# A change to a kernel

A Trainium2 kernel in raw Bass. Each change is traced through the code before it is run; then its result is given, and at the end why.

## The inputs

From the reference program:

~~~python
D_MODEL = 1024
BATCH = 1
SEQ = 512
DEPTH = 2
CHUNK = 64
N_MIXERS = 2
EPS = 1e-6
RET_HEADS = 4
RET_QK_DIM = D_MODEL // RET_HEADS
RET_V_DIM = 2 * D_MODEL // RET_HEADS
RET_QK_WIDTH = RET_HEADS * RET_QK_DIM
RET_WIDTH = RET_HEADS * RET_V_DIM
ROPE_BASE = 10000.0
ATT_HEADS = 16
ATT_HEAD_DIM = 2 * D_MODEL // ATT_HEADS
ATT_WIDTH = ATT_HEADS * ATT_HEAD_DIM
LEFT_CHUNKS = 8
BAND = (LEFT_CHUNKS + 1) * CHUNK
MAX_REL = 2 * CHUNK
N_RET_LAYERS = (DEPTH + 1) // 2
N_ATT_LAYERS = DEPTH // 2
DEPTH_2 = 1
D_MIX = 1024
GDN_HEADS = 4
GDN_HEAD_DIM = 128
GDN_WIDTH = 512
GDN_CONV = 4
GDN_CHUNK = 64
DSA_HEADS = 4
DSA_HEAD_DIM = 64
DSA_WIDTH = 256
DSA_Q_RANK = 256
DSA_KV_RANK = 128
IDX_HEADS = 4
IDX_DIM = 64
DSA_TOPK_MAX = 256
Q_BLOCK = 128
CONV_CH = 256
CONV_WIDTH = 31
MEM_LEN = 256
XA_HEADS = 4
XA_HEAD_DIM = 128
XA_WIDTH = 512
D_FF = 4 * D_MODEL
N_IN = 3 * GDN_WIDTH + GDN_WIDTH + 2 * GDN_HEADS + DSA_Q_RANK + DSA_KV_RANK + IDX_DIM + IDX_HEADS + 2 * CONV_CH
def setup_inputs(seed=0):
    out = dict(first_inputs(seed))
    for name, value in second_inputs(seed + 1).items():
        if name != "x":
            out[name + "_2"] = value
    return out
def setup_inputs(seed=0):
    import zlib
    import numpy as np
    out = dict(_drawn_inputs(seed))
    spreads = {}
    factors = {'att_q_g': 6.611,
     'att_k_g': 7.118,
     'norm_mix_2': 3.734,
     'gdn_norm_2': 8.0,
     'dsa_q_norm_2': 8.0,
     'dsa_k_norm_2': 8.0,
     'conv_dw_b_2': 6.028,
     'conv_ln_g_2': 28.724,
     'conv_ln_b_2': 22.474,
     'norm_mem_2': 8.0,
     'norm_cross_2': 8.0,
     'xa_q_norm_2': 8.0,
     'xa_k_norm_2': 8.0,
     'norm_mlp_2': 12.751}
    for name, (base, spread) in spreads.items():
        noise = np.random.default_rng([zlib.crc32(name.encode()), seed]).standard_normal(out[name].shape)
        drawn = base * np.exp(spread * noise) if base else spread * noise
        out[name] = __import__('jax').numpy.asarray(drawn.astype(out[name].dtype))
    for name, factor in factors.items():
        out[name] = (out[name] * factor).astype(out[name].dtype)
    return out
~~~

## The kernel

This version passes the check below. Parts that the changes do not touch are left out, as marked.

~~~python
from contextlib import ExitStack
import numpy as np
import concourse.bass as bass
from concourse import mybir
ALU = mybir.AluOpType
ACT = mybir.ActivationFunctionType
AX = mybir.AxisListType
F32 = mybir.dt.float32
F32R = mybir.dt.float32r
I32 = mybir.dt.int32
P = 128
D = 1024
S = 512
KT = D // P
NT = S // P
# ... lines 16 to 19 left out
AH, AD = 16, 128
# ... lines 21 to 42 left out
UNITS = [
    ("ret", RH * 12), ("ret_out", 16), ("att", AH // 2 * 8), ("att_out", 16),
# ... lines 45 to 64 left out
class Steps:
# ... lines 66 to 68 left out
    def done(self, name=None):
        self.count += 1
        if name is not None:
            self.marks[name] = (self.count, self.loop)
        return self.sem, 1
# ... lines 74 to 80 left out
    def at(self, name, i=None):
        value, loop = self.known.get(name, (1, None))
        if loop is None:
            return self.sem, value
        per, start, first = self.known["loop " + loop]
        return self.sem, (i - first) * per + value
    def last(self):
        if self.loop is None:
            return self.sem, self.count
        per, start, first = self.known.get("loop " + self.loop, (0, 0, 0))
        return self.sem, (self.i - self.first) * per + self.count
    def after(self, name, turns):
        value, loop = self.known.get(name, (1, None))
        per, start, first = self.known.get("loop " + str(loop), (0, 0, 0))
        return self.sem, (turns - 1) * per + value
def build(nc, ins, out, known):
    ctx = ExitStack()
    with ctx:
        def sb(name, shape, dt=F32, where=ctx):
            return where.enter_context(nc.sbuf_tensor(name, shape, dt))
        def sem(name):
            return ctx.enter_context(nc.semaphore(name))
# ... lines 103 to 133 left out
        acc = [ctx.enter_context(nc.psum_tensor(f"acc{b}", [P, S], F32)) for b in range(2)]
        sc = [ctx.enter_context(nc.psum_tensor(f"sc{b}", [P, S], F32)) for b in range(2)]
        ob = [ctx.enter_context(nc.psum_tensor(f"ob{b}", [P, S], F32)) for b in range(2)]
# ... lines 137 to 151 left out
        PE = Steps(sem("tensor_steps"), known.get("PE", {}))
        AC = Steps(sem("scalar_steps"), known.get("AC", {}))
        V = Steps(sem("vector_steps"), known.get("V", {}))
        G = Steps(sem("gpsimd_steps"), known.get("G", {}))
        VG = Steps(sem("gate_sums"), known.get("VG", {}))
        PA = Steps(sem("ada_products"), known.get("PA", {}))
# ... lines 158 to 160 left out
        def at(name, shape, offset, dt=F32):
            size = 4
            for n in shape[1:]:
                size *= n
            assert offset + size <= REGION, (name, offset + size)
            return nc.alloc_sbuf_tensor_at(name, shape, dt, offset=region + offset)
        KB = 1024
        Yh = at("Yh", [P, 16, S], 0, F32R)
        Yl = at("Yl", [P, 16, S], 32 * KB, F32R)
        W = 64 * KB
        ada_w0 = [at(f"ada_w0{n}", [P, KT, S], n * 16 * KB) for n in range(4)]
        ADA_PART = [(1, 0), (0, 0), (1, 4), (0, 4)]
        ada_g0 = at("ada_g0", [P, KT, D], 0)
        x_tok = at("x_tok", [P, NT, D], W)
        ada_accg = at("ada_accg", [P, D], W + 39 * KB)
        ada_acc1 = at("ada_acc1", [P, 3 * D], W)
        ada_w1 = at("ada_w1", [P, 2, 3 * D], W + 12 * KB)
        q_ = at("ret_q", [P, 2, S], W)
        k_ = at("ret_k", [P, 2, S], W + 4 * KB)
        v_ = at("ret_v", [P, NT, RV], W + 8 * KB)
        s_ = at("ret_gate", [P, 4, S], W + 16 * KB)
        t_ = at("ret_scores", [P, 10 * P], W + 24 * KB)
        tmp = at("ret_tmp", [P, 2, S], W + 29 * KB)
        dec = at("ret_decay", [P, S], W + 33 * KB)
        cos_ = at("cos", [P, S], W + 35 * KB)
        sin_ = at("sin", [P, S], W + 37 * KB)
        ang = at("ang", [P, S], W + 24 * KB)
        pos = at("pos", [P, S], W + 26 * KB, I32)
        o_ = [q_[:, 0, :], q_[:, 1, :], k_[:, 0, :], k_[:, 1, :]]
        aq = at("att_q", [P, 2, S], W)
        ak = at("att_k", [P, 2, S], W + 4 * KB)
# ... lines 192 to 198 stand in the diff
        ph = at("mix_first_high", [P, KT, S], W, F32R)
        pl = at("mix_first_low", [P, KT, S], W + 16 * KB, F32R)
        Mh = at("Mh", [P, KT, S], 0, F32R)
# ... lines 202 to 256 left out
        fsq = at("mlp_squares", [P, KT, S], W)
        fscale = at("mlp_scale", [P, S], W + 16 * KB)
# ... lines 259 to 284 left out
        KOFF = [0, 512, 896, 1152]
# ... lines 286 to 293 left out
        def product(e, bank, u, c, rhs_high, rhs_low, start=True, stop=True, k1=KT, inputs=None, late=None, hook=None):
            s = c % RING
            e.wait_ge(split_done, u + 1)
            for k in range(k1):
                if inputs is not None:
                    e.wait_ge(*V.at(f"{inputs}h{k}"))
                if late is not None and late[0] == k:
                    e.wait_ge(*late[1])
# ... lines 302 to 307 left out
                if hook is not None:
                    hook(k)
        def feat(e, bank, u, c, inputs=None):
# ... lines 311 to 331 left out
        def tok(e, u, c, tag, free, lh=hh, ll=hl, tiles=NT, between=None, banks=acc):
# ... lines 333 to 335 left out
            for t in range(tiles):
# ... lines 337 to 344 left out
                if t == tiles - 1:
# ... lines 346 to 404 left out
        def norm_vector(e, tag, g, bias=None, xin=None, normed=None, hhi=None, hlo=None, n=S):
            xin, normed, hhi, hlo = (xT, hn, hh, hl) if xin is None else (xin, normed, hhi, hlo)
            e.wait_ge(*PE.at(f"{tag}bc"))
            def rest(k):
                e.wait_ge(*AC.at(f"{tag}hi{k}"))
                x, high = normed[:, k, :], hhi[:, k, :].bitcast(F32)
                if bias is None:
                    e.tensor_tensor(hlo[:, k, :], x, high, ALU.subtract).then_inc(*V.done(f"{tag}h{k}"))
                else:
                    e.scalar_tensor_tensor(out=hlo[:, k, :], in0=x, scalar=bias(k), in1=high,
                                           op0=ALU.add, op1=ALU.subtract).then_inc(*V.done(f"{tag}h{k}"))
# ... lines 416 to 431 left out
        def out_squares(e, tag, turns, tiles, before=None):
            with e.Fori(0, turns) as i:
# ... lines 434 to 436 left out
                for b in range(tiles):
                    e.wait_ge(*V.at(f"{tag}x{b}", i))
                    e.activation(sq[:, b % 2, :].unsqueeze(1), xT[:, bass.ds(i * tiles + b, 1), :], ACT.Square)\
# ... lines 440 to 452 left out
        def flat_low(e, tag, j, g):
            e.wait_ge(*AC.at(f"{tag}hi{j}"))
            e.scalar_tensor_tensor(out=hl[:, j, :], in0=xT[:, j, :], scalar=sm(g, j, 1), in1=hh[:, j, :].bitcast(F32),
                                   op0=ALU.mult, op1=ALU.subtract).then_inc(*V.done(f"{tag}h{j}"))
        def out_tensor(e, tag, free, ready, gaps=None, between=None):
            c = U[tag]
            def turn(i):
                for half in range(2):
                    for b in range(2):
# ... lines 462 to 465 left out
                        product(e, ob[b], c + i * 4 + 2 * half + b, c + 2 * half + b,
                                lambda k: Yh[:, 8 * half + k, :], lambda k: Yl[:, 8 * half + k, :],
                                start=(half == 0), stop=(half == 1),
                                hook=None if between is None else lambda k: between(i, half, b, k))
# ... lines 470 to 498 left out
        def gate_sum(e, k):
            for half in range(2):
                c = slice(half * S, (half + 1) * S)
                x, o = ada_g0[:, k, c], sc[half][:, :] if k < KT - 1 else ada_accg[:, c]
                if k == 0:
                    step(e, e.tensor_scalar(o, x, cond[:, 0, 0:1], None, ALU.mult), VG)
                else:
                    step(e, e.scalar_tensor_tensor(out=o, in0=x, scalar=cond[:, 0, k:k + 1], in1=sc[half][:, :],
# ... lines 507 to 515 left out
        def _(e):
# ... lines 517 to 523 left out
            def load_ada0(n):
                part, k0 = ADA_PART[n]
                for j in range(KT // 2):
                    e.dma_start(ada_w0[n][:, 2 * j:2 * j + 2, :],
                                rows(ins["ada_w"][0], 2 * j, 2 * j + 2, part * D + k0 * P, S)).then_inc(ada_in[n][j], 16)
# ... lines 529 to 534 left out
            def load_ret(i, js):
                for j in js:
                    part, width, tile = columns_of[j]
                    c = U["ret"] + j
                    load(c + i * 12, c, i, rows(w, 0, KT, first[part] + i * width + tile * P))
# ... lines 540 to 557 left out
            with e.Fori(0, AH // 2) as i:
                for j in range(8):
                    c = U["att"] + j
                    load(c + i * 8, c, i, rows(w1, 0, KT, (j // 2) * AH * AD + (i * 2 + j % 2) * AD))
# ... lines 562 to 591 left out
        def _(e):
            def split(s, turn, k1=KT):
# ... lines 594 to 600 left out
                for k0 in range(0, k1, KT // 2):
                    low = e.tensor_tensor(wl[:, s, k0:k0 + KT // 2, :], raw[:, s, k0:k0 + KT // 2, :],
                                          wh[:, s, k0:k0 + KT // 2, :].bitcast(F32), ALU.subtract)
# ... lines 604 to 618 left out
            def split_low(u, half):
                s, k0 = u % RING, half * KT // 2
                e.wait_ge(high_done, u + 1)
                low = e.tensor_tensor(wl[:, s, k0:k0 + KT // 2, :], raw[:, s, k0:k0 + KT // 2, :],
                                      wh[:, s, k0:k0 + KT // 2, :].bitcast(F32), ALU.subtract)
# ... lines 624 to 644 left out
            def first_inverse(t):
                e.tensor_tensor(gTT[:, t, :, :], every(ident), gM0[t // 2][:, t % 2, :, :], ALU.subtract)\
# ... lines 647 to 672 left out
        def _(e):
# ... lines 674 to 692 left out
            def ada_rows(n):
                e.wait_ge(*PA.at(f"rows{n}"))
                e.wait_ge(*(PA.at(f"cols{n - 2}") if n >= 2 else AC.at(f"n0ss{NT - 1}")))
                e.activation(sq[:, n % 2, :], sc[n % 2][:, :], ACT.Copy).then_inc(*AC.done(f"rows{n}"))
# ... lines 697 to 711 left out
            with e.Fori(0, RH) as i:
# ... lines 713 to 732 left out
                for n in range(4):
# ... lines 734 to 736 left out
                    e.activation((dg if n == 0 else sc[n % 2])[:, :], ob[n % 2][:, :], ACT.Square)\
# ... lines 738 to 782 left out
                    e.wait_ge(*PE.at(f"{t}cols{j - 2}", i))
                e.activation(sq[:, j % 2, :], acc[j % 2][:, :], ACT.Square).then_inc(*AC.done(f"{t}sq{j}"))
                e.activation(dst, acc[j % 2][:, :], ACT.Copy,
                             scale=(qk_gain[:, 0:1] if j < 2 else 1.0)).then_inc(*AC.done(f"{t}qk{j}"))
# ... lines 787 to 794 stand in the diff
                    x = aS[:, h, QOFF[n]:QOFF[n] + (n + 1) * P]
                    r = h * 4 + n
                    e.activation(x, x, ACT.Exp, bias=amax[:, 0, r:r + 1], accum_out=amax[:, 1, r:r + 1])\
                     .then_inc(*AC.done(f"{t}exp{h}{n}"))
# ... lines 799 to 801 left out
                 .then_inc(*AC.done(f"{t}yh{h}"))
            def att_value(i, t, b):
                c = U["att"] + i * 8
# ... lines 805 to 812 stand in the diff
            e.wait_ge(*V.at("n1t0"))
            e.wait_ge(*V.at("mask"))
            for h in range(2):
# ... lines 816 to 824 left out
            with e.Fori(1, AH // 2) as i:
                AC.enter("att_scalar", i, 1)
                att_evict(i, "a", 0)
                att_turned(i, "a", 0, (0, 1))
# ... lines 829 to 831 left out
                att_turned(i, "a", 0, (2, 3))
                att_evict(i, "a", 2)
                att_turned(i, "a", 1, (0, 1))
                att_high(i - 1, i, "a", 0)
                att_evict(i, "a", 3)
                att_turned(i, "a", 1, (2, 3))
# ... lines 838 to 844 left out
                AC.leave(AH // 2 - 1)
            att_turned(0, "z", 0, (0, 1))
            att_exp(0, "z", 1)
            att_turned(0, "z", 0, (2, 3))
            att_high(AH // 2 - 1, 0, "z", 0)
            att_turned(0, "z", 1, range(NT))
            att_high(AH // 2 - 1, 0, "z", 1)
            e.wait_ge(bias_in[0], 32 * (AH // 2 + 1))
            e.wait_ge(bias_in[1], 32 * (AH // 2))
# ... lines 854 to 921 left out
            def dsa_relu(n):
                w_ = (n // DH + 2) * P
                e.wait_ge(*PE.at(f"d_idx{n}"))
                x = (sc + ob)[n % 4][:, 0:w_]
# ... lines 926 to 1026 left out
            def dsa_probs(g, h, part):
                if g:
                    e.wait_ge(*PE.at("d_o0"))
                e.wait_ge(*PE.at(f"d_pt{g}{h}{part}"))
                a = 0
                for n in range(*TURNED[part]):
                    w_ = (NT - n) * P
                    e.activation(dP[:, h, KOFF[n]:KOFF[n] + w_], bc[:, a:a + w_], ACT.Copy)\
                     .then_inc(*AC.done(f"d_ptc{g}{h}{part}"))
# ... lines 1036 to 1039 left out
            for n in range(SLOTS + 2):
# ... lines 1041 to 1045 left out
                if 1 <= n <= SLOTS:
# ... lines 1047 to 1049 left out
                    e.activation(gX[:, (n - 1) % 2, :, :], heads(sc[(n - 1) % 2]), ACT.Copy)\
# ... lines 1051 to 1074 left out
            for t in range(NT):
                e.wait_ge(*PE.at(f"g_vn{t}"))
                e.activation(gvn[:, t % 2, :, :], heads(sc[t % 2]), ACT.Copy).then_inc(*AC.done(f"g_vnc{t}"))
# ... lines 1078 to 1128 left out
            def cross_exp(h):
                e.wait_ge(*V.at(f"x_nm{h}"))
                for t in range(NT):
                    r = 4 * h + t
                    e.activation(xS[:, h, t, :], sc[t // 2][:, (t % 2) * MEM:(t % 2 + 1) * MEM], ACT.Exp,
# ... lines 1134 to 1186 left out
        def _(e):
# ... lines 1188 to 1200 left out
            def ada_rows(n):
                if n >= 2:
                    e.wait_ge(*AC.at(f"rows{n - 2}"))
                for k in range(KT):
# ... lines 1205 to 1207 left out
                    last = e.matmul(sc[n % 2][32 * g:32 * g + 32, :], cond[:, 0, k:k + 1].to_broadcast([P, 32]),
                                    ada_w0[n][:, k, :], start=(k < 4), stop=(k >= 4))
                last.then_inc(*PA.done(f"rows{n}"))
            def ada_turned(n):
                part, k0 = ADA_PART[n]
                c = part * KT + k0
# ... lines 1214 to 1249 left out
            def ret_head(i):
# ... lines 1251 to 1259 left out
                for n in range(NT):
                    if n >= 2:
                        e.wait_ge(*V.at(f"r_s{n - 2}", i))
                    for d in range(2):
                        last = e.matmul(sc[n % 2][:, 0:(NT - n) * P], k_[:, d, n * P:(n + 1) * P],
# ... lines 1265 to 1270 left out
                for n in range(4):
                    if n >= 2:
                        e.wait_ge(*AC.at(f"r_oc{n - 2}", i))
                    for t in range(NT):
                        last = e.matmul(ob[n % 2][:, t * P:S], v_[:, t, n * P:(n + 1) * P],
                                        t_[:, KOFF[t]:KOFF[t] + (NT - t) * P], start=(t == 0), stop=(t == NT - 1))
# ... lines 1277 to 1300 left out
            for n in range(0, KT, 2):
                for half in range(2):
                    for b in range(2):
# ... lines 1304 to 1312 left out
                        product(e, acc[b], u, u, lambda k: Yh[:, 8 * half + k, :], lambda k: Yl[:, 8 * half + k, :],
                                start=(half == 0), stop=(half == 1), hook=ada1_columns if last_unit else None)
# ... lines 1315 to 1319 left out
            for n in range(16, 24):
                last = e.matmul(sc[0][:, n:n + 1], ada_acc1[:, n * P:(n + 1) * P], ones[:, 0:1], start=True, stop=True)
            last.then_inc(*PE.done("ada1gate"))
            norm_spread(e, "n1")
            def att_scores(i, t, h, n):
# ... lines 1325 to 1331 left out
                e.matmul(sc[n % 2][:, 0:(n + 1) * P], aq[:, h, n * P:(n + 1) * P], ak[:, h, 0:(n + 1) * P],
                         start=True, stop=True).then_inc(*PE.done(f"{t}sc{h}{n}"))
            def att_turned(i, t, h, n):
                r = h * NT + n
# ... lines 1336 to 1344 stand in the diff
                last.then_inc(*PE.done(f"{t}pt{h}{n}"))
# ... lines 1346 to 1354 stand in the diff
                if n >= 2:
                    e.wait_ge(*V.at(f"{t}sum{n - 2}", i))
                turned_squares(e, sq[:, n % 2, :], (st, bc)[n % 2], f"{t}cols{n}")
            def att_qk(i, t, free, inputs=None):
# ... lines 1359 to 1367 left out
                for j in range(4):
# ... lines 1369 to 1372 left out
                    if t == "a":
                        if j == 0:
                            att_scores(i, t, 1, 2)
                            att_scores(i, t, 1, 3)
                            att_turned(i, t, 0, 0)
                            att_turned(i, t, 0, 1)
                        if j == 1:
                            att_turned(i, t, 0, 2)
                            att_turned(i, t, 0, 3)
                        if j == 2:
                            att_values(i, t, 0)
                            att_turned(i, t, 1, 0)
                            att_turned(i, t, 1, 1)
                        if j == 3:
                            att_turned(i, t, 1, 2)
                            att_turned(i, t, 1, 3)
            def att_vg(i, t):
# ... lines 1390 to 1392 left out
                def values_and_spread():
                    if t == "a":
                        att_values(i, t, 1)
                    e.wait_ge(*V.at(f"{t}root", i))
                    spread(e, f"{t}bc0", c0=8)
                tok(e, c + 4, U["att"] + 4, f"{t}v", [AC.at(f"{t}qk2", i), AC.at(f"{t}qk3", i)],
                    between={0: last_sums, 1: values_and_spread})
                e.wait_ge(*V.at(f"{t}k0", i))
# ... lines 1401 to 1411 stand in the diff
            att_qk(0, "p", lambda j: V.at(f"ret_outx{KT - 1}"), "n1")
            att_vg(0, "p")
            with e.Fori(1, AH // 2) as i:
# ... lines 1415 to 1417 left out
                PE.leave(AH // 2 - 1)
            def last_scores():
                att_scores(AH // 2, "z", 1, 2)
# ... lines 1421 to 1433 stand in the diff
                    for b in range(2):
                        if half == 0:
                            e.wait_ge(*(V.at(f"att_outx{n + b - 2}") if n else V.at(f"ag{b}", AH // 2 - 1)))
                        if n == 0 and b == 0:
                            e.wait_ge(*ready[half])
# ... lines 1439 to 1447 stand in the diff
                e.wait_ge(*AC.at(f"att_outsq{KT - 1}"))
                columns(e, sq[:, 1, :], 0, False, "last", f"nmcols{KT - 1}")
            def small_transposes():
# ... lines 1451 to 1493 left out
            def dsa_index(n):
# ... lines 1495 to 1502 left out
                e.matmul((sc + ob)[n % 4][:, 0:(t + 1) * P], dqi[r0:r0 + DD, h // 2, t * P:(t + 1) * P],
# ... lines 1504 to 1531 left out
            def gdn_grams(t):
# ... lines 1533 to 1538 left out
                for h in range(GH):
                    k = gqkv[:, 4 + h, t * P:(t + 1) * P]
                    last = e.matmul((sc + ob)[t][:, h * P:(h + 1) * P], k, k, start=True, stop=True)
                last.then_inc(*PE.done(f"g_kk{t}"))
            def gdn_products(t):
                e.wait_ge(*V.at(f"g_AT{t}"))
                e.wait_ge(*V.at("g_silu7"))
                for h in range(GH):
                    last = e.matmul((sc + ob)[t][:, h * P:(h + 1) * P], gqkv[:, 4 + h, t * P:(t + 1) * P],
# ... lines 1548 to 1563 left out
            for p in range(len(MIX)):
                u = U["mix"] + p
                if p == 0:
                    pair(e, u, u, "np", [V.at(f"att_outx{KT - 2 + b}") for b in range(2)], ph, pl,
# ... lines 1568 to 1570 left out
                if p >= 4:
# ... lines 1572 to 1576 left out
                    product(e, acc[p % 2], u, u, lambda k: hh[:, k, :], lambda k: hl[:, k, :],
                            hook=second_index if p == 11 else None)
# ... lines 1579 to 1624 left out
            def dsa_scores(g, h, part):
                r0 = h * DD
                i = g * 2 + h
                if part:
                    e.wait_ge(*V.at(f"d_s{i}{part - 1}"))
# ... lines 1630 to 1632 left out
                for n in range(*SCORES[part]):
# ... lines 1634 to 1636 left out
                last.then_inc(*PE.done(f"d_sc{i}{part}"))
            def dsa_transposes(g, h, part):
                e.wait_ge(*V.at(f"d_norm{g}{h}"))
                if part or h:
                    e.wait_ge(*AC.at(f"d_ptc{g}{h}{part - 1}" if part else f"d_ptc{g}02"))
# ... lines 1642 to 1644 left out
                for n in range(*TURNED[part]):
# ... lines 1646 to 1648 left out
                last.then_inc(*PE.done(f"d_pt{g}{h}{part}"))
            def dsa_values(g):
                e.wait_ge(*AC.at(f"d_ptc{g}12"))
                for n in range(NT):
                    for h in range(2):
                        last = e.matmul(bc[h * DD:(h + 1) * DD, n * P:S], dv[:, n, :],
                                        dP[:, h, KOFF[n]:KOFF[n] + (NT - n) * P], start=(n == 0), stop=(n == NT - 1))
# ... lines 1656 to 1662 left out
            def inverse_left(n):
# ... lines 1664 to 1666 left out
                for h in range(GH):
                    last = e.matmul(sc[n % 2][:, h * P:(h + 1) * P], gMT[:, n % 2, h, :], gT[:, n % 2, h, :],
# ... lines 1669 to 1696 left out
            def scan_values(t):
# ... lines 1698 to 1702 left out
                for h in range(GH):
                    last = e.matmul(sc[t % 2][:, h * P:(h + 1) * P], gTT[:, t, h, :], gvtok[:, t, h, :],
# ... lines 1705 to 1707 left out
            def scan_correction(t):
                e.wait_ge(*V.at(f"g_S{t - 1}"))
                e.wait_ge(*AC.at(f"g_wc{t}"))
                for h in range(GH):
                    last = e.matmul(sc[t % 2][:, h * P:(h + 1) * P], gwT[:, t, h, :], gst[(t - 1) % 2][:, h, :],
# ... lines 1713 to 1801 left out
            for t in range(NT):
# ... lines 1803 to 1805 left out
                spread(e, f"g_obc{t}", c0=4 * t, bank=sc[t % 2])
# ... lines 1807 to 1815 left out
            def out_flat(name, ready, k1, between=None, late=None):
                e.wait_ge(*ready)
                for j in range(KT):
                    if name == "mix_out" and j < 3:
                        mix_out_part(j, range(4))
                    else:
# ... lines 1822 to 1824 left out
                        product(e, bank, U[name] + j, U[name] + j, lambda k: Mh[:, k, :], lambda k: Ml[:, k, :], k1=k1,
                                late=late if j == 0 else None)
# ... lines 1827 to 1855 left out
            for h in range(XH):
                spread(e, f"x_bc{h}", 2, c0=16 + 2 * h, bank=(bc, ob[0], ob[1], sc[1])[h])
# ... lines 1858 to 1861 left out
            def cross_scores(h):
                if h == 0:
                    e.wait_ge(*V.at(f"x_kn{XH - 1}"))
                for n in range(2):
                    if h:
                        e.wait_ge(*AC.at(f"x_exp{h - 1}{2 * n + 1}"))
                    for t in range(2 * n, 2 * n + 2):
                        last = e.matmul(sc[n][:, (t % 2) * MEM:(t % 2 + 1) * MEM], xq[:, h, t * P:(t + 1) * P],
# ... lines 1870 to 1913 left out
            out_flat("xa_out", V.at("x_lo2"), 4, late=(3, V.at("x_lo3")))
# ... lines 1915 to 1944 left out
        def _(e):
# ... lines 1946 to 1968 left out
            for part in TURN_PARTS:
                step(e, e.scalar_tensor_tensor(out=ang[:, :], in0=tmp[:, 0, :], scalar=-part, in1=ang[:, :],
# ... lines 1971 to 1979 left out
            def ada_mod(n):
                part, k0 = ADA_PART[n]
                c = part * KT + k0
                e.wait_ge(*PA.at(f"cols{n}"))
                m = mod[:, 0, part, k0:k0 + 4]
                step(e, e.tensor_tensor(m, mod_bank[n][:, c:c + 4], sm("ada_b0", c, 4), ALU.add), V, f"mod0{n}")
                if part == 1:
# ... lines 1987 to 1991 left out
            def low(k):
                e.wait_ge(*AC.at(f"n0hi{k}"))
                e.scalar_tensor_tensor(out=hl[:, k, :], in0=hn[:, k, :], scalar=mod[:, 0, 0, k:k + 1],
                                       in1=hh[:, k, :].bitcast(F32), op0=ALU.add, op1=ALU.subtract)\
# ... lines 1996 to 2014 left out
            with e.Fori(0, RH) as i:
                V.enter("ret_vector", i)
                c = U["ret"] + i * 12
                for a, x in ((0, q_), (2, k_)):
# ... lines 2019 to 2025 left out
                    e.tensor_tensor(x1, x1, t2, ALU.subtract).then_inc(*V.done(f"r_rope{a}"))
                    step(e, e.tensor_tensor(x2, x2, t1, ALU.add), V, f"r_rope{a + 1}")
                e.wait_ge(decay_in, i * 16 + 16)
                for n in range(NT):
                    e.wait_ge(*PE.at(f"r_sc{n}", i))
                    e.tensor_tensor(t_[:, KOFF[n]:KOFF[n] + (NT - n) * P], sc[n % 2][:, 0:(NT - n) * P],
# ... lines 2032 to 2038 left out
                for n in range(1, 4):
                    e.wait_ge(*AC.at(f"r_sq{n}", i))
                    step(e, e.tensor_tensor(dg[:, :], dg[:, :], sc[n % 2][:, :], ALU.add), V, f"r_ss{n}")
# ... lines 2042 to 2048 left out
                def rest(n):
                    e.wait_ge(*AC.at(f"r_yh{n}", i))
                    e.tensor_tensor(Yl[:, bass.ds(i * 4 + n, 1), :], o_[n].unsqueeze(1),
                                    Yh[:, bass.ds(i * 4 + n, 1), :].bitcast(F32), ALU.subtract)\
# ... lines 2053 to 2107 left out
            step(e, e.tensor_tensor(mod[:, 1, 2, :], sc[0][:, 16:24], sm("ada_b1", 16, 8), ALU.add), V, "mod1gate")
            for h in range(2):
                e.memset(ab[0:CHUNK, h, S - CHUNK:S], NEG).then_inc(*V.done("mask"))
            def att_scores(i, t, h, n):
                x = aS[:, h, QOFF[n]:QOFF[n] + (n + 1) * P]
                r = h * 4 + n
                e.wait_ge(*PE.at(f"{t}sc{h}{n}", i))
                step(e, e.scalar_tensor_tensor(out=x, in0=sc[r % 2][:, 0:(n + 1) * P], scalar=rs[:, 0, r:r + 1],
# ... lines 2116 to 2129 left out
            def att_out_value(i, t, h):
                e.wait_ge(*PE.at(f"{t}o{h}", i))
                e.scalar_tensor_tensor(out=ay[:, h, :], in0=sc[h][:, :], scalar=0.5, in1=ag[:, h, :],
                                       op0=ALU.mult, op1=ALU.mult).then_inc(*V.done(f"{t}y{h}"))
            def att_low(pair, i, t, h):
                e.wait_ge(*AC.at(f"{t}yh{h}", i))
# ... lines 2136 to 2145 stand in the diff
                e.tensor_reduce(rs[:, 1, 4 * n:4 * n + 4], (st, bc)[n % 2][:, :].rearrange("p (t n) -> p t n", t=NT),
                                AX.X, ALU.add).then_inc(*V.done(f"{t}sum{n}"))
            def att_roots(i, t):
                e.wait_ge(*V.last())
                step(e, e.tensor_scalar(rs[:, 1, 0:16], rs[:, 1, 0:16], 1.0 / AD, EPS, ALU.mult, ALU.add), V)
                roots(e, 0, 16, f"{t}root")
                step(e, e.tensor_scalar(rs[:, 0, 0:8], rs[:, 0, 0:8], AD ** -0.5, None, ALU.mult), V)
# ... lines 2153 to 2157 left out
                e.scalar_tensor_tensor(out=ag[:, h, :], in0=ag[:, h, :], scalar=1.0, in1=acc[h][:, :],
                                       op0=ALU.add, op1=ALU.mult).then_inc(*V.done(f"{t}g{h}"))
            def att_second(i, t):
# ... lines 2161 to 2166 stand in the diff
                att_normalize(i, t, 0)
                att_gate(i, t, 1)
                e.wait_ge(bias_in[1], i * 32 + 32)
# ... lines 2170 to 2174 left out
            att_key(0, "p", 0)
            att_second(0, "p")
            with e.Fori(1, AH // 2) as i:
# ... lines 2178 to 2187 stand in the diff
                att_key(i, "a", 0)
                att_low(i - 1, i, "a", 1)
# ... lines 2190 to 2198 stand in the diff
                                       op0=ALU.mult, op1=ALU.add).then_inc(*V.done(f"att_outx{n}"))
            def att_out_sum(n):
                e.wait_ge(*AC.at(f"att_outsq{n}"))
# ... lines 2202 to 2206 left out
            def first_low(n):
                e.wait_ge(*AC.at(f"nphi{n}"))
                e.scalar_tensor_tensor(out=pl[:, n, :], in0=xT[:, n, :], scalar=sm("norm_mix", n, 1),
                                       in1=ph[:, n, :].bitcast(F32), op0=ALU.mult, op1=ALU.subtract).then_inc(*V.done(f"nph{n}"))
# ... lines 2211 to 2221 left out
            def mix_low(k):
                e.wait_ge(*AC.at(f"nmhi{k}"))
                e.tensor_tensor(hl[:, k, :], hn[:, k, :], hh[:, k, :].bitcast(F32), ALU.subtract).then_inc(*V.done(f"nmh{k}"))
# ... lines 2225 to 2246 left out
            def conv_input(j):
                e.wait_ge(*AC.at(f"mx{2 * j + 1}"))
                e.scalar_tensor_tensor(out=sc[j][:, :], in0=cg[:, j, :], scalar=1.0, in1=cy[:, j, :],
                                       op0=ALU.add, op1=ALU.mult).then_inc(*V.done(f"c_in{j}"))
            cw = SMALL["conv_dw"][0]
            def conv_tap(j, k):
                w_ = small[:, cw + j * CONVW + CONVW - 1 - k:cw + j * CONVW + CONVW - k]
                if k == 0:
                    e.wait_ge(*V.at(f"c_in{j}"))
                    e.tensor_scalar(co[:, j, :], sc[j][:, :], w_, None, ALU.mult).then_inc(*V.done(f"c_{k}{j}"))
                else:
                    e.wait_ge(*V.at(f"c_{k - 1}{j}"))
                    e.scalar_tensor_tensor(out=co[:, j, k:], in0=sc[j][:, 0:S - k], scalar=w_, in1=co[:, j, k:],
# ... lines 2260 to 2288 left out
            def index_sums(t):
                w_ = (t + 1) * P
                x = score[:, WOFF[t]:WOFF[t] + w_]
                for h in range(DH):
# ... lines 2293 to 2295 left out
                    if h == 0:
                        step(e, e.tensor_scalar(x, (sc + ob)[n % 4][:, 0:w_], wcol, None, ALU.mult), V, f"d_sum{n}")
                    else:
                        step(e, e.scalar_tensor_tensor(out=x, in0=(sc + ob)[n % 4][:, 0:w_], scalar=wcol, in1=x,
# ... lines 2300 to 2303 left out
            def keep_round(r):
# ... lines 2305 to 2309 left out
                for t in range(1, NT):
                    keys = slice(WOFF[t], WOFF[t] + (t + 1) * P)
# ... lines 2312 to 2314 left out
            def keep_mask(t):
                keys = slice(WOFF[t], WOFF[t] + (t + 1) * P)
# ... lines 2317 to 2323 left out
            def gdn_differences(t):
                e.wait_ge(*PE.at(f"g_D{t}"))
                e.wait_ge(*AC.at(f"g_eD{t}"))
                for h in range(GH):
                    r = 4 * t + h
                    e.scalar_tensor_tensor(out=gG[:, t, h, :], in0=ob[t % 2][:, h * P:(h + 1) * P],
                                           scalar=gc[:, 6, r:r + 1], in1=negsT[:, :], op0=ALU.subtract, op1=ALU.add)\
# ... lines 2331 to 2339 left out
            def centre():
                e.wait_ge(*PE.at("c_mbc"))
                for j in range(2):
                    e.tensor_tensor(co[:, j, :], co[:, j, :], bc[:, :], ALU.subtract).then_inc(*V.done(f"c_centered{j}"))
# ... lines 2344 to 2353 left out
            def conv_low():
                for j in range(2):
                    e.wait_ge(*AC.at(f"c_hi{j}"))
                    e.scalar_tensor_tensor(out=Ml[:, 6 + j, :], in0=co[:, j, :], scalar=0.5,
                                           in1=Mh[:, 6 + j, :].bitcast(F32), op0=ALU.mult, op1=ALU.subtract)\
# ... lines 2359 to 2383 left out
            step(e, e.tensor_tensor(gc[:, 8, :], bc[:, 16:32], gc[:, 6, :], ALU.subtract), V, "g_dld")
# ... lines 2385 to 2409 left out
            for t in range(NT):
                gdn_rows(t, "g_kk", sc + ob, gAT, "g_AT")
# ... lines 2412 to 2428 left out
            for t in (2, 3, 0, 1):
                gdn_rows(t, "g_kq", sc + ob, gQKT, "g_QKT")
            def dsa_scores(g, h, part):
                i = g * 2 + h
                e.wait_ge(*PE.at(f"d_sc{i}{part}"))
                if g:
                    e.wait_ge(*PE.at(f"d_pt0{h}{(1, 2, 2)[part]}"))
                a = 0
                for n in range(*SCORES[part]):
# ... lines 2438 to 2441 left out
                    e.scalar_tensor_tensor(out=x, in0=st[:, a:a + w_], scalar=dsc[:, col:col + 1], in1=m,
                                           op0=ALU.mult, op1=ALU.add).then_inc(*V.done(f"d_s{i}{part}"))
                    a += w_
                e.wait_ge(*V.last())
                for n in range(*SCORES[part]):
# ... lines 2447 to 2449 left out
                if part == 2:
# ... lines 2451 to 2461 left out
            def dsa_low(g):
                e.wait_ge(*AC.at(f"d_hi{g}"))
                e.tensor_tensor(Ml[:, 4 + g, :], bc[:, :], Mh[:, 4 + g, :].bitcast(F32), ALU.subtract)\
                 .then_inc(*V.done(f"d_lo{g}"))
            for n in range(SLOTS + 2):
                if n >= 2:
# ... lines 2468 to 2470 left out
                    e.tensor_tensor(x, x, half_columns(acc[m % 2][:, :], m, 1), ALU.subtract)\
# ... lines 2472 to 2517 left out
            def scaled(t):
                e.wait_ge(*PE.at(f"g_obc{t}"))
                e.scalar_tensor_tensor(out=goz[:, t, :, :], in0=goz[:, t, :, :], scalar=gc[:, 14, 0:1],
                                       in1=bank(sc[t % 2]), op0=ALU.mult, op1=ALU.mult).then_inc(*V.done(f"g_y{t}"))
            def low(t):
                e.wait_ge(*AC.at(f"g_hi{t}"))
                e.tensor_tensor(Ml[:, 0:GH, t * P:(t + 1) * P], goz[:, t, :, :],
                                Mh[:, 0:GH, t * P:(t + 1) * P].bitcast(F32), ALU.subtract).then_inc(*V.done(f"g_lo{t}"))
# ... lines 2526 to 2556 left out
            def memory_low(n):
                e.wait_ge(*AC.at(f"nkhi{n}"))
                k = slice(4 * n, 4 * n + 4)
                e.tensor_tensor(ml[:, k, :], mT[:, k, :], mh[:, k, :].bitcast(F32), ALU.subtract).then_inc(*V.done(f"nkh{n}"))
# ... lines 2561 to 2579 left out
            for h in range(XH):
                e.wait_ge(*PE.at(f"x_bc{h}"))
                e.tensor_tensor(xk[:, h, :], xk[:, h, :], (bc, ob[0], ob[1], sc[1])[h][:, 0:MEM], ALU.mult)\
# ... lines 2583 to 2595 left out
            def cross_maxima(h):
                for n in range(2):
                    r = 4 * h + 2 * n
                    e.wait_ge(*PE.at(f"x_sc{h}{n}"))
                    e.tensor_reduce(amax[:, 2, r:r + 2], sc[n][:, :].rearrange("p (t m) -> p t m", t=2), AX.X, ALU.max)\
# ... lines 2601 to 2739 left out
~~~

## The check

Each version is built for the chip and then run in the instruction-level simulator with its race detector on. The run must end, and the outputs must be finite and agree with the reference within bounds. A version can fail by a data race, a semaphore race, a deadlock, NaN or inf, wrong values, a read of memory that it has not written, or a refusal by the build. The simulator fills memory that was never written with NaN and refuses most reads of bytes that still belong to an earlier tile.

## Change 1, to the kernel above

~~~diff
--- before.py
+++ after.py
@@ -192,7 +192,11 @@
         av = at("att_v", [P, NT, 2 * AD], W + 8 * KB)
         ag = at("att_gate", [P, 2, S], W + 12 * KB)
         aS = at("att_scores", [P, 2, 10 * P], W + 16 * KB)
-        aP = at("att_probs_t", [P, 2, 10 * P], W + 26 * KB)
+        avh = at("att_v_high", [P, NT - 1, 2 * AD], W + 8 * KB, F32R)
+        avl = Yl[:, 14:16, :].rearrange("p h (t n) -> p h t n", t=NT)
+        aP = at("att_probs_t", [P, 10 * P], W + 26 * KB)
+        aPh = at("att_probs_high", [P, 9 * P], W + 26 * KB, F32R)
+        aPl = at("att_probs_low", [P, 9 * P], W + 31 * KB, F32R)
         ab = at("att_bias", [P, 2, S], W + 36 * KB)
         ay = at("att_y", [P, 2, S], W + 40 * KB)
         amax = sb("amax", [P, 3, 16])
@@ -787,8 +791,8 @@
             def att_turned(i, t, h, ns):
                 for n in ns:
                     e.wait_ge(*PE.at(f"{t}pt{h}{n}", i))
-                    e.activation(aP[:, h, KOFF[n]:KOFF[n] + (NT - n) * P], ob[n % 2][:, 0:(NT - n) * P],
-                                 ACT.Copy).then_inc(*AC.done(f"{t}pt{h}{n}"))
+                    e.activation((aP if n == NT - 1 else aPh)[:, KOFF[n]:KOFF[n] + (NT - n) * P],
+                                 ob[n % 2][:, 0:(NT - n) * P], ACT.Copy).then_inc(*AC.done(f"{t}pt{h}{n}"))
             def att_exp(i, t, h):
                 e.wait_ge(*V.at(f"{t}nm{h}", i))
                 for n in range(NT):
@@ -805,8 +809,12 @@
                 e.wait_ge(*(PE.at(f"{t}v", i) if b == 0 else (unit_used, c + 6)))
                 if t == "a" and b == 0:
                     e.wait_ge(*PE.at("ao1", i))
-                e.activation(av[:, 2 * b:2 * b + 2, :], acc[b][:, :].rearrange("p (t n) -> p t n", t=2),
-                             ACT.Copy).then_inc(*AC.done(f"{t}v{b}"))
+                if b == 0:
+                    e.activation(avh[:, 0:2, :], acc[0][:, :].rearrange("p (t n) -> p t n", t=2),
+                                 ACT.Copy).then_inc(*AC.done(f"{t}v0"))
+                else:
+                    e.activation(avh[:, 2, :], acc[1][:, 0:256], ACT.Copy).then_inc(*AC.done(f"{t}v2"))
+                    e.activation(av[:, 3, :], acc[1][:, 256:512], ACT.Copy).then_inc(*AC.done(f"{t}v1"))
             def att_gate(i, t, h):
                 e.wait_ge(unit_used, U["att"] + i * 8 + 7 + h)
                 e.activation(ag[:, h, :], acc[h][:, :], ACT.Tanh, scale=0.5).then_inc(*AC.done(f"{t}th{h}"))
@@ -1336,9 +1344,9 @@
                 if n == 0:
                     e.wait_ge(*(V.at(f"{t}norm1", i) if h else V.at("anorm0", i - 1)))
                 if r >= 2:
-                    e.wait_ge(*AC.at(f"{t}pt{(r - 2) // NT}{(r - 2) % NT}", i))
+                    e.wait_ge(*(AC.at(f"{t}pt03", i) if r == 5 else V.at(f"{t}pl{(r - 2) // NT}{(r - 2) % NT}", i)))
                 else:
-                    e.wait_ge(*AC.at(f"apt1{n + 2}", i - 1))
+                    e.wait_ge(*(AC.at("apt13", i - 1) if n else V.at("apl12", i - 1)))
                 for m in range(n, NT):
                     last = e.transpose(ob[n % 2][:, (m - n) * P:(m - n + 1) * P],
                                        aS[:, h, QOFF[m] + n * P:QOFF[m] + (n + 1) * P], ident)
@@ -1346,9 +1354,14 @@
             def att_values(i, t, h):
                 e.wait_ge(*V.at(f"{t}s1{h + 2}", i))
                 e.wait_ge(*AC.at(f"{t}pt{h}3", i))
-                for n in range(NT):
-                    last = e.matmul(sc[h][:, n * P:S], av[:, n, h * P:(h + 1) * P],
-                                    aP[:, h, KOFF[n]:KOFF[n] + (NT - n) * P], start=(n == 0), stop=(n == NT - 1))
+                e.wait_ge(*V.at(f"{t}pl{h}2", i))
+                for n in range(NT - 1):
+                    o, part = sc[h][:, n * P:S], slice(KOFF[n], KOFF[n] + (NT - n) * P)
+                    e.matmul(o, avh[:, n, h * P:(h + 1) * P], aPh[:, part], start=(n == 0), stop=False)
+                    e.matmul(o, avh[:, n, h * P:(h + 1) * P], aPl[:, part], start=False, stop=False)
+                    e.matmul(o, avl[:, h, n, :], aPh[:, part], start=False, stop=False)
+                last = e.matmul(sc[h][:, (NT - 1) * P:S], av[:, NT - 1, h * P:(h + 1) * P],
+                                aP[:, KOFF[NT - 1]:KOFF[NT - 1] + P], start=False, stop=True)
                 last.then_inc(*PE.done(f"{t}o{h}"))
             def att_squares(i, t, n):
                 e.wait_ge(*AC.at(f"{t}sq{n}", i))
@@ -1401,11 +1414,12 @@
                 spread(e, f"{t}bc1", c0=12)
                 att_scores(i, t, 0, 0)
                 att_scores(i, t, 0, 1)
-                e.wait_ge(*AC.at(f"{t}v0", i))
+                e.wait_ge(*V.at(f"{t}vl0", i))
                 feat(e, acc[0], c + 6, U["att"] + 6)
                 att_scores(i, t, 0, 2)
                 att_scores(i, t, 0, 3)
                 e.wait_ge(*AC.at(f"{t}v1", i))
+                e.wait_ge(*V.at(f"{t}vl1", i))
                 feat(e, acc[1], c + 7, U["att"] + 7)
                 att_scores(i, t, 1, 0)
                 att_scores(i, t, 1, 1)
@@ -1421,13 +1435,20 @@
                 att_scores(AH // 2, "z", 1, 3)
                 att_turned(AH // 2, "z", 0, 0)
                 att_turned(AH // 2, "z", 0, 1)
-            def last_values():
-                att_turned(AH // 2, "z", 0, 2)
-                att_turned(AH // 2, "z", 0, 3)
-                att_values(AH // 2, "z", 0)
-                for n in range(NT):
-                    att_turned(AH // 2, "z", 1, n)
-                att_values(AH // 2, "z", 1)
+            def last_turned(k):
+                if k == 1:
+                    att_turned(AH // 2, "z", 0, 2)
+                    att_turned(AH // 2, "z", 0, 3)
+                if k == 4:
+                    att_values(AH // 2, "z", 0)
+                    att_turned(AH // 2, "z", 1, 0)
+                    att_turned(AH // 2, "z", 1, 1)
+                if k == 7:
+                    att_turned(AH // 2, "z", 1, 2)
+                    att_turned(AH // 2, "z", 1, 3)
+            def last_values(k):
+                if k == 1:
+                    att_values(AH // 2, "z", 1)
             ready = [V.at("ayl1", AH // 4), V.at("ayl1", AH // 4 + 2)]
             for n in range(0, KT, 2):
                 for half in range(2):
@@ -1439,9 +1460,10 @@
                         u = U["att_out"] + 2 * n + 2 * half + b
                         product(e, acc[b], u, u, lambda k: Yh[:, 8 * half + k, :], lambda k: Yl[:, 8 * half + k, :],
                                 start=(half == 0), stop=(half == 1),
-                                late=(6, V.at("zyl1")) if n == 0 and half == 1 and b == 0 else None)
-                        if n == 0 and half == 0:
-                            (last_scores, last_values)[b]()
+                                late=(6, V.at("zyl1")) if n == 0 and half == 1 and b == 0 else None,
+                                hook={(0, 1): last_turned, (1, 0): last_values}.get((half, b)) if n == 0 else None)
+                        if n == 0 and half == 0 and b == 0:
+                            last_scores()
             def mix_squares():
                 e.wait_ge(*V.at(f"att_outss{KT - 2}"))
                 columns(e, dg, 0, "first", False)
@@ -2136,10 +2158,24 @@
                 e.tensor_tensor(Yl[:, bass.ds(pair * 2 + h, 1), :], ay[:, h, :].unsqueeze(1),
                                 Yh[:, bass.ds(pair * 2 + h, 1), :].bitcast(F32), ALU.subtract)\
                  .then_inc(*V.done(f"{t}yl{h}"))
+            def att_probs_low(i, t, h, n):
+                part = slice(KOFF[n], KOFF[n] + (NT - n) * P)
+                e.wait_ge(*AC.at(f"{t}pt{h}{n}", i))
+                e.tensor_tensor(aPl[:, part], ob[n % 2][:, 0:(NT - n) * P], aPh[:, part].bitcast(F32), ALU.subtract)\
+                 .then_inc(*V.done(f"{t}pl{h}{n}"))
+            def att_value_low(i, t, b):
+                tiles = slice(2 * b, 2 + b)
+                e.wait_ge(*AC.at(f"{t}v{b}", i))
+                e.tensor_tensor(avl[:, :, tiles, :].rearrange("p h t n -> p t h n"),
+                                acc[b][:, 0:(512, 256)[b]].rearrange("p (t h n) -> p t h n", h=2, n=AD),
+                                avh[:, tiles, :].bitcast(F32).rearrange("p t (h n) -> p t h n", h=2), ALU.subtract)\
+                 .then_inc(*V.done(f"{t}vl{b}"))
             def att_first(i, t):
                 for n in (2, 3):
                     att_scores(i, t, 1, n)
                 att_maxima(t, 1)
+                att_probs_low(i, t, 0, 0)
+                att_probs_low(i, t, 0, 1)
                 att_normalize(i, t, 1)
             def att_sum(i, t, n):
                 e.wait_ge(*PE.at(f"{t}cols{n}", i))
@@ -2161,6 +2197,8 @@
                 att_key(i, t, 1)
                 e.wait_ge(bias_in[0], i * 32 + 32)
                 for n in range(NT):
+                    if n % 2 == 0:
+                        att_value_low(i, t, n // 2)
                     att_scores(i, t, 0, n)
                 att_maxima(t, 0)
                 att_gate(i, t, 0)
@@ -2178,10 +2216,14 @@
                 V.enter("att_vector", i, 1)
                 att_first(i, "a")
                 att_sum(i, "a", 0)
+                att_probs_low(i, "a", 0, 2)
                 att_sum(i, "a", 1)
                 att_out_value(i, "a", 0)
+                att_probs_low(i, "a", 1, 0)
+                att_probs_low(i, "a", 1, 1)
+                att_low(i - 1, i, "a", 0)
                 att_sum(i, "a", 2)
-                att_low(i - 1, i, "a", 0)
+                att_probs_low(i, "a", 1, 2)
                 att_sum(i, "a", 3)
                 att_roots(i, "a")
                 att_out_value(i, "a", 1)
@@ -2190,9 +2232,14 @@
                 att_second(i, "a")
                 V.leave(AH // 2 - 1)
             att_first(0, "z")
-            for h in range(2):
-                att_out_value(0, "z", h)
-                att_low(AH // 2 - 1, 0, "z", h)
+            att_probs_low(0, "z", 0, 2)
+            att_out_value(0, "z", 0)
+            att_probs_low(0, "z", 1, 0)
+            att_probs_low(0, "z", 1, 1)
+            att_low(AH // 2 - 1, 0, "z", 0)
+            att_probs_low(0, "z", 1, 2)
+            att_out_value(0, "z", 1)
+            att_low(AH // 2 - 1, 0, "z", 1)
             def att_out_add(n):
                 e.wait_ge(unit_used, U["att_out"] + n // 2 * 4 + n % 2 + 3)
                 e.scalar_tensor_tensor(out=xT[:, n, :], in0=acc[n % 2][:, :], scalar=mod[:, 1, 2, n:n + 1], in1=xT[:, n, :],
~~~

### Trace

1. The hunks, in order.
   - Buffers: `avh` [P,3,256] F32R at W+8 KB. `avl` is a view of `Yl[:, 14:16, :]`. `aP` becomes one head wide, [P,1280] at W+26 KB. `aPh` [P,1152] F32R sits at W+26 KB and `aPl` [P,1152] F32R at W+31 KB.
   - Scalar `att_turned`: writes `aPh` for n=0..2 and `aP` for n=3, from `ob[n % 2]`.
   - Scalar `att_value`: b=0 writes `avh[:, 0:2]`; b=1 writes `avh[:, 2]` (new mark v2), then `av[:, 3]` (v1).
   - Tensor `att_turned`: the `ob` reuse waits move to V `pl` marks, except r=5 and r=1.
   - Tensor `att_values`: three F32R products for n=0..2, an F32 product for n=3, and a new wait on `pl{h}2`.
   - `att_vg`: waits on `vl0` and `vl1`.
   - `last_turned` and `last_values` become hooks inside the products of `att_out`.
   - Vector: new `att_probs_low` and `att_value_low`; their calls in the loop and the tail; `att_low` for head 0 moves ahead of sum 2.

2. Bytes. `avh` takes 3072 B, W+8 KB to W+11 KB; `av[:, 3, :]` starts at 8 KB + 3·1024 = W+11 KB, so the two are disjoint. `aPh` ends at 26 KB + 4608 B. `aP[:, 1152:1280]` starts exactly there and ends at W+31 KB. `aPl` ends at W+35.5 KB, below `ab` at W+36 KB. KOFF[2]+256 = 1152, which is the width of `aPh`. The old `aP` reached W+36 KB, so the footprint does not grow.

3. Is `avl` safe inside `Yl`? Loop turns 1..7 store `pair*2 + h` with pair = i-1, so rows 0..13. Rows 14 and 15 are stored only by `att_low(AH // 2 - 1, 0, "z", h)`. Before row 14, V runs `att_out_value(0, "z", 0)`, which waits `PE zo0`, the last reader of `avl[:, 0]`. Row 15 likewise follows `zo1`. The retention output product reads rows 14 and 15 earlier on PE; the first write of `avl` waits AC `pv0`, which waits PE `pv`, a later matmul. The Trainium skill's TensorE page says matmuls start and complete in program order, so the reuse closes.

4. Who writes `avl` before it is read? b=0 gives `tiles` 0:2 and b=1 gives 2:3, for both heads. The products read n=0,1,2 only. PE waits `vl0` and `vl1` in `att_vg` before the next turn's values, so all three are present.

5. Operand shapes. For b=0 the output is [P,2,2,128] with steps 128, 512, 1; in0 is `acc[0]` split (t h n); in1 is `avh` split likewise. For b=1, `acc[1][:, 0:256]` gives [P,1,2,128]. That is three free dimensions, and the Trainium skill's page on DVE operands gives tensor_tensor three 3-D patterns, partitions being separate. Only one input is PSUM. `aPh`, `aPl`, `avh` and `avl` are F32R and are written under F32R names; the n=3 product is F32 on both sides.

6. Accumulation group: n=0 starts over all 512 columns of `sc[h]`; every later matmul has start=False. The last covers columns 384:512 as before. No other start falls in that bank within the group.

7. Single-head `aPh`: can head 1 overwrite what head 0's values still read? AC's write for head 1 waits PE `pt10`. In trip j=2 PE issues `att_values(i, t, 0)` before `att_turned(i, t, 1, 0)`, and in the tail both sit at k==4 in that order. PE completes in order, so the write follows the reads. V's read of `aPh` in `pl00..pl02` is also earlier: r=4 waits `pl02`, and the V count is cumulative. Across turns, `pt00` follows values 1 and r=0 waits `apl12`.

8. Banks `ob`. r=2 waits pl00, r=3 pl01, r=4 pl02, r=5 AC pt03, r=6 pl10, r=7 pl11. For r=5 the last reader of `ob[1]` is r=3, n=3, read by AC alone. For r=1 it is r=7, also AC alone. Each V read waits AC's `pt` of the same tile, so ACT and DVE do not meet in one bank. Closed.

9. Banks `acc`. V reads `acc[0]` after AC v0 and `acc[1]` after AC v1, and v1 follows v2 on a FIFO queue. `feat(acc[0])` waits vl0; `feat(acc[1])` waits v1 and vl1. Closed.

10. Deadlock in the loop, a middle turn. V runs: scores 12,13, maxima, pl00, pl01, normalize 1, sum0, pl02, sum1, value 0, pl10, pl11, low 0, sum2, pl12, sum3, roots, value 1. PE at j=1 needs pl00 and pl01, which need AC pt00 and pt01 and stand behind scores 12 and 13, whose matmuls PE issued at j=0. At j=2 values 0 needs pl02, behind sum0; `cols0` is issued in lines 1369-1372, left out, but `att_evict(2)` reuses `sq[:, 0]` after it. At j=3 turned 12 needs pl10, behind sum1 and value 0. AC runs turned 1 (0,1), high 0, evict 3, turned 1 (2,3). High 0 needs only V's value 0, so low 0 before sum2 makes no cycle. Values 1 needs pl12, which needs pt12 from j=3 and sum2. Sum3 follows pl12 and its columns come from `last_sums`, issued before values 1. No printed edge closes a loop.

11. Deadlock in `att_second`. V does vl0, scores 00, 01, vl1, 02, 03. PE does scores 00, 01, waits vl0, feat 6, scores 02, 03, waits vl1. AC v1 waits `unit_used` at c+6, which counts the value units and not feat 6. A cycle would close if AC ran exp 0 before value b=1. Lines 838 to 844, which hold that order, are left out, and nothing printed shows it.

12. The tail. At (0,1): k=1 turns 02, 03 after pl00, pl01. At k=4, values 0 waits pl02; V reaches it after normalize 1, and AC turned 0 (2,3) follows exp 1. V then does value 0. AC `att_high(..., "z", 0)` precedes turned 1, and V's value 0 precedes pl10, so they agree. At k=7, turned 12 waits pl10 and 13 waits pl11. V low 0, then pl12. At (1,0), k=1, values 1 runs; V value 1, AC high 1, V low 1 give `zyl1`, awaited at k=6, five trips after the hook. Rows 14 and 15 are read only at k=6,7.

13. `ready[1]` names turn 6, while rows 12, 13 come from turn 7. PE has by then waited `zpl02`, a later V count, so rows 12 and 13 have landed. The hooks write `sc` and `ob` only, never the open groups in `acc`.

14. After the tail, the `pl` buffer (W+16 to 32 KB) overlaps `aPh` and `aPl`; V writes it after `zo1`. `ob[0]`'s last reader zpl12 was awaited by PE in values 1.

15. Weighing: no fault was met. Three F32R terms drop only low×low, so values should hold. The riskiest new access is `avl` inside `Yl`, closed by `att_out_value`'s wait on `PE.at(f"{t}o{h}", i)` ahead of each `att_low`. The residual risk is the unseen scalar order in step 11. The forecast is a pass.

Verdict before the run: it passes the check (chance of passing: 85 in 100).

### Result

The version passed the check. It also gave the right result on a Trainium2 chip.

## Why change 1 passed

A near version failed with a data race:

~~~text
PsumBankConflict: PSUM bank conflict (core 0): DVE READ(acc1) and the earlier Activation READ(acc1) both use PSUM bank 1, partitions 0-31, and nothing orders them: the earlier instruction is Activation instruction #171 and engine DVE is only synchronized with Activation instructions through #170.
Prior Instruction I-1803 : ACT Activation out=[dt.float32@att_v_79_set+768:[[1024, 128], [1, 256]]] in=[dt.float32@acc1_set+256:[[512, 128], [1, 256]], 0, 1, 0] func=ActivationFunctionType.Copy  update:S[scalar_steps]++1
[cut]
~~~

From that version to this one:

~~~diff
--- before.py
+++ after.py
@@ -2166,5 +2166,5 @@
             def att_value_low(i, t, b):
                 tiles = slice(2 * b, 2 + b)
-                e.wait_ge(*AC.at(f"{t}v{2 * b}", i))
+                e.wait_ge(*AC.at(f"{t}v{b}", i))
                 e.tensor_tensor(avl[:, :, tiles, :].rearrange("p h t n -> p t h n"),
                                 acc[b][:, 0:(512, 256)[b]].rearrange("p (t h n) -> p t h n", h=2, n=AD),
~~~

The near version broke on bank `acc[1]`. The Scalar engine reads it twice: `avh[:, 2, :]` takes columns 0:256 and signals `v2`, then `av[:, 3, :]` takes 256:512 and signals `v1`. The Vector engine then reads 0:256 in `att_value_low`. The columns of the second Scalar read and the Vector read are disjoint, but the bank is one. The Trainium skill's PSUM page decides the case: two engines on one bank and quadrant collide, reads against reads and disjoint columns included.

The line that holds is `e.wait_ge(*AC.at(f"{t}v{b}", i))`. For b=1 it waits `v1`, the later of the two reads on an in-order queue, so both are finished. For b=0 both versions wait `v0`.

The near version waited `f"{t}v{2 * b}"`, which for b=1 is `v2`. That covers the first read only. The message fits: the Vector engine is synchronized through Activation #170, and #171 reads `acc1_set+256` into `att_v_79_set+768`, which is `av[:, 3, :]` (3·256 = 768). The Vector instruction is cut from the message; as the two versions differ only in this wait, and for b=0 it is the same, it is `att_value_low` with b=1. The chip ran this version correctly; the near version on a chip is not run.

The trace in hindsight. The forecast was right. Step 9 decided it: V reads "`acc[1]` after AC v1, and v1 follows v2 on a FIFO queue" is exactly the order the near version lacked. 

Step 15 named `avl` inside `Yl` as the riskiest access; the near version's message points to `acc[1]` instead. Step 11 rested on the left-out lines 838 to 844 for the Scalar order, and step 10 on left-out lines for where `cols0` and the columns of `last_sums` are issued. The passing run settles those doubts for deadlock, and it settles step 15's expectation that the values hold.

To carry over. When one engine's read of a PSUM bank and quadrant is split into two instructions and a second engine is added as a reader, check that its wait covers the last of the two, even if it reads only the columns of the first.
